# A change to a kernel

A Trainium2 kernel in Tile. Each change is traced through the code before it is run; then its result is given, and at the end why.

## The inputs

From the reference program:

~~~python
D_MODEL = 1024
BATCH = 1
SEQ = 1024
DEPTH = 1
GM_WIDTH = D_MODEL
GM_GROUPS = 8
GM_GROUP_DIM = GM_WIDTH // GM_GROUPS
GM_CHUNK = 128
SSM_D_INNER = 2 * D_MODEL
SSM_HEAD_DIM = 64
SSM_HEADS = SSM_D_INNER // SSM_HEAD_DIM
SSM_GROUPS = 8
SSM_HEADS_PER_GROUP = SSM_HEADS // SSM_GROUPS
SSM_STATE = 128
SSM_CONV = 4
SSM_CHUNK = 128
SSM_CONV_DIM = SSM_D_INNER + 2 * SSM_GROUPS * SSM_STATE
N_BRANCH = 2
SPLITS = (
    GM_WIDTH,
    2 * GM_WIDTH,
    3 * GM_WIDTH,
    3 * GM_WIDTH + SSM_D_INNER,
    3 * GM_WIDTH + SSM_D_INNER + SSM_CONV_DIM,
    3 * GM_WIDTH + SSM_D_INNER + SSM_CONV_DIM + SSM_HEADS,
    3 * GM_WIDTH + SSM_D_INNER + SSM_CONV_DIM + SSM_HEADS + D_MODEL,
)
N_IN = 3 * GM_WIDTH + SSM_D_INNER + SSM_CONV_DIM + SSM_HEADS + N_BRANCH * D_MODEL
EPS = 1e-6
kernel_name = "hybrid_gmlp_ssd_gated_merge"
_drawn_inputs = setup_inputs
def setup_inputs(seed: int = 0) -> dict:
    key = jax.random.key(seed)
    ks = jax.random.split(key, 24)
    nrm = jax.random.normal
    L, D = DEPTH, D_MODEL
    dt0 = jnp.exp(jax.random.uniform(ks[10], (L, SSM_HEADS), minval=np.log(1e-3), maxval=np.log(1e-1)))
    return {
        "x": nrm(ks[0], (BATCH, SEQ, D), jnp.float32),
        "c": nrm(ks[1], (BATCH, D), jnp.float32),
        "ada_w": nrm(ks[2], (L, D, 3 * D), jnp.float32) * D ** -0.5,
        "ada_b": 0.01 * nrm(ks[3], (L, 3 * D), jnp.float32),
        "norm_w": 1.0 + 0.1 * nrm(ks[4], (L, D), jnp.float32),
        "w_in": nrm(ks[5], (L, D, N_IN), jnp.float32) * D ** -0.5,
        "gm_ln_w": 1.0 + 0.1 * nrm(ks[6], (L, GM_WIDTH), jnp.float32),
        "gm_ln_b": 0.01 * nrm(ks[7], (L, GM_WIDTH), jnp.float32),
        "gm_ws": nrm(ks[8], (L, GM_GROUPS, GM_CHUNK, GM_CHUNK), jnp.float32) * GM_CHUNK ** -0.5,
        "gm_bs": 1.0 + 0.1 * nrm(ks[9], (L, GM_GROUPS, GM_CHUNK), jnp.float32),
        "conv_w": nrm(ks[11], (L, SSM_CONV, SSM_CONV_DIM), jnp.float32) * SSM_CONV ** -0.5,
        "conv_b": 0.01 * nrm(ks[12], (L, SSM_CONV_DIM), jnp.float32),
        "dt_bias": dt0 + jnp.log(-jnp.expm1(-dt0)),
        "a_log": jnp.log(jax.random.uniform(ks[13], (L, SSM_HEADS), minval=1.0, maxval=16.0)),
        "d_skip": 1.0 + 0.1 * nrm(ks[14], (L, SSM_HEADS), jnp.float32),
        "ssm_norm_w": 1.0 + 0.1 * nrm(ks[15], (L, SSM_D_INNER), jnp.float32),
        "w_proj_a": nrm(ks[16], (L, GM_WIDTH, D), jnp.float32) * GM_WIDTH ** -0.5,
        "w_proj_b": nrm(ks[17], (L, SSM_D_INNER, D), jnp.float32) * SSM_D_INNER ** -0.5,
        "w_out": nrm(ks[18], (L, D, D), jnp.float32) * D ** -0.5,
        "final_norm_w": 1.0 + 0.1 * nrm(ks[19], (D,), jnp.float32),
    }
def setup_inputs(seed=0):
    import zlib
    import numpy as np
    out = dict(_drawn_inputs(seed))
    spreads = {}
    factors = {'ada_b': 5.493,
     'gm_ln_w': 3.422,
     'gm_ln_b': 39.527,
     'conv_b': 24.003,
     'd_skip': 20.294,
     'gm_bs': 2.72}
    for name, (base, spread) in spreads.items():
        noise = np.random.default_rng([zlib.crc32(name.encode()), seed]).standard_normal(out[name].shape)
        drawn = base * np.exp(spread * noise) if base else spread * noise
        out[name] = __import__('jax').numpy.asarray(drawn.astype(out[name].dtype))
    for name, factor in factors.items():
        out[name] = (out[name] * factor).astype(out[name].dtype)
    return out
~~~

## The kernel

This version passes the check below. Parts that the changes do not touch are left out, as marked.

~~~python
from contextlib import ExitStack
import concourse.bass as bass
import concourse.tile as tile
from concourse import mybir
from concourse._compat import with_exitstack
from concourse.masks import make_identity
F32 = mybir.dt.float32
F32R = mybir.dt.float32r
I32 = mybir.dt.int32
AF = mybir.ActivationFunctionType
ALU = mybir.AluOpType
PSUM = bass.MemoryType.PSUM
# ... lines 13 to 35 left out
):
# ... lines 37 to 83 left out
    def rsqrt(dst, v, tmp):
        V.tensor_scalar(dst.bitcast(I32), v.bitcast(I32), -0.5, float(0x5F3759DF),
                        op0=ALU.mult, op1=ALU.add)
        for _ in range(3):
# ... lines 88 to 108 left out
    hpool = tc.tile_pool(name="hpool", bufs=1, reuse_waits="tile")
# ... lines 110 to 131 left out
    w4 = [w4p, 6]
    def wide(name, dt=F32):
        return w4[0].tile([P, S], dt, name=name, tag="w4", bufs=w4[1])
    with tc.tile_pool(name="p0", bufs=1, reuse_waits="tile") as p0:
# ... lines 136 to 192 left out
        def warm(n):
            for _ in range(n):
# ... lines 195 to 223 left out
        def transposes(n, h):
            k = KS[n]
            px = pxs[n, h] if n + h == 0 else ax(f"px{n}_{h}", "px")
# ... lines 227 to 287 left out
        def squares(a, b):
# ... lines 289 to 318 left out
        for _ in range(6):
# ... lines 320 to 341 left out
        for _ in range(2):
# ... lines 343 to 348 left out
        for _ in start:
# ... lines 350 to 386 left out
        for n in range(1, KT):
            todo = prepare(n + 1) if n + 1 < KT else {}
            for at, _ in enumerate(first_products(n), 1):
# ... lines 390 to 416 left out
        at = 0
# ... lines 418 to 440 left out
        return psum.tile([P, 512], F32, name=name, tag="bk", bufs=6)
    tasks = []
    slot = [0]
    def later(delay, f, *a):
        tasks.append((slot[0] + delay, f, a))
# ... lines 446 to 451 left out
    def wt(name, tag, bufs, dt=F32R):
# ... lines 453 to 484 left out
    def pair(name, ops, done1, done2, after=None, whole=False):
        keep = pin if name in first_c1 and not p2r else lambda i: i
        after = after or (lambda n: None)
# ... lines 488 to 496 left out
        c1 = first_c1.pop(name) if name in first_c1 else wide(f"c1{name}")
        out(A.copy, c1[:, 0:512], px)
        after(0)
        py = bank(f"y{name}")
# ... lines 501 to 505 left out
        if pending:
            pending.pop()()
# ... lines 508 to 706 left out
    def wb_parts(i, name, at, n, t):
        hl = pre.tile([P, n, 2, 2 * P], F32R, name=f"{name}{at}_{i}", tag=name)
# ... lines 709 to 717 left out
    def wb_sums(i):
        raw = wbr.pop(i)
# ... lines 720 to 726 left out
    def v_block():
        V_OPS = (("p1", "b11", "x"), ("p5", "t1", "y"), ("p6", "t2", "x"), ("p3", "b22", "y"), ("p7", "t3", "x"),
                 ("p2", "b21", "y"), ("p4", "t4", "x"))
        units = [(nm, k) for nm, _, _ in V_OPS for k in range(4)]
        kept, wops, pair_of = {}, {}, {}
        early = 6
        def quadrant(nm, k):
            r, c = {"11": (0, 0), "21": (0, 1), "22": (4, 1), "12": (4, 0)}[nm]
            w = wt(f"av{nm}_{k}", "ws", 8, F32)
# ... lines 736 to 742 left out
        def operands(u):
            nm, k = units[u]
            q = pair_of.pop(u)
# ... lines 746 to 753 left out
            elif nm == "p3":
                t = kept.pop(k)
# ... lines 756 to 764 left out
        live, loaded = [0], [0]
        def ahead():
            while loaded[0] < len(units) and live[0] + (2 if units[loaded[0]][0] in ("p5", "p7") else 1) <= 8:
# ... lines 768 to 807 left out
        for u, (nm, k) in enumerate(units):
            _, bn, pn = V_OPS[u // 4]
# ... lines 810 to 822 left out
            if u:
                wops.pop(u)
# ... lines 825 to 850 left out
    def mix(g):
        vn = vns.pop(g)
        ya = wide(f"ya{g}")
        gs = slice(g * P, (g + 1) * P)
        for q in range(2):
            pm = bank(f"mix{g}_{q}")
# ... lines 857 to 910 left out
    for g in range(NG):
        jobs.append(convs.pop(0))
        jobs.append((f"uz{g}", COL_ZG + g * P, COL_U + g * P, zg_done(g), u_done(g), g))
    light = [p for q in zip(light, gpairs[:5] + [None] * 3) for p in q if p]
    while convs:
        jobs.append(convs.pop(0))
        for _ in range(1 if len(convs) in (1, 4, 7) else 2):
            jobs.append(light.pop(0))
    tail = gpairs[5:]
    def fac(t, g, s):
        return t.rearrange("p (c h) -> p c h", h=NH)[:, 2 * s : 2 * s + 2, HPG * g : HPG * (g + 1)]
    NSET = 5
    nstep = [0]
    work, last, posts = [], {}, []
    def link(key, f):
        if key in last:
            with tc.issue_after(last[key]):
                i = f()
        else:
            i = f()
        last[key] = i.ins
        return i
    def beside_step():
        for w in work:
            if w[0] <= slot[0]:
                work.remove(w)
                w[1](*w[2:])
                return
    class Group:
        def __init__(self, g):
            self.g, self.pre, self.st, self.yz, self.y = g, {}, None, {}, {}
        def fetch(self, s):
            g, nm = self.g, f"{self.g}_{s}"
            n = nstep[0] % NSET
            nstep[0] += 1
            pool, b = (p2r, 2) if n < 2 else (p2q, NSET - 2)
            dcy = pool.tile([P, HPG, 2, P], F32, name=f"dcy{nm}", tag="dcy", bufs=b)
            load(dcy.rearrange("p h i l -> p (h i l)"),
                 acs_d[g, s].rearrange("h t -> (h t)").unsqueeze(0).to_broadcast([P, HPG * 256]))
            sl = pool.tile([P, 6, 256], F32, name=f"sl{nm}", tag="sl", bufs=b)
            load(sl, s_d[g][:, s])
            if n < 2:
                ea = p2r.tile([P, 2, 256], F32, name=f"ea{nm}", tag="ea", bufs=2)
            else:
                ea = turn(ea_r, f"ea{nm}", F32).rearrange("p (j t) -> p j t", j=2)
            self.pre[s] = (sl, dcy, ea)
        def mask(self, s):
            sl, dcy, ea = self.pre[s]
            for hh in range(2):
                link("A", lambda: A.activation(ea[hh * HD : (hh + 1) * HD],
                                               dcy.rearrange("p (j e) i l -> p e j (i l)", e=2)[hh * HD : (hh + 1) * HD, hh],
                                               AF.Exp))
            d8 = dcy.rearrange("p h i l -> p (h i) l")
            link("G", lambda: G.affine_select(out=d8, in_=d8, compare_op=ALU.is_ge, fill=-1e30, base=0,
                                pattern=[[0, 2 * HPG], [1, P]], channel_multiplier=-1))
        def decay(self, s):
            dcy, sub = self.pre[s][1], fac(nacs, self.g, s)
            for i in range(2):
                for h in range(HPG):
                    link("A", lambda: A.activation(dcy[:, h, i, :], dcy[:, h, i, :], AF.Exp,
                                                   bias=sub[:, i, h : h + 1]))
        def prep(self, s):
            g, nm = self.g, f"{self.g}_{s}"
            sl, dcy, ea = self.pre[s]
            px, pc = bank(f"px{nm}"), bank(f"pc{nm}")
            for i in range(2):
                tsl = slice(i * P, (i + 1) * P)
                mm(pc[:, i * P : (i + 1) * P], sl[:, 1, tsl], sl[:, 0, tsl])
                tp(pc[:, 256 + i * P : 256 + (i + 1) * P], sl[:, 1, tsl], ident)
                tp(px[:, i * 256 : i * 256 + P], sl[:, 2, tsl], ident)
                tp(px[:, i * 256 + P : i * 256 + 256], sl[:, 3, tsl], ident)
            x4 = px.rearrange("p (i h w) -> p i h w", i=2, h=HPG)
            xs = []
            d3 = dcy.rearrange("p h i l -> p h (i l)")
            link("V", lambda: V.tensor_tensor(d3, d3, pc[:, 0:256].unsqueeze(1).to_broadcast([P, HPG, 256]), op=ALU.mult))
            for v, f in (("xd", dthq), ("xe", dde)):
                t = p2x.tile([P, 512], F32, name=f"{v}{nm}", tag=v, bufs=3)
                link("V", lambda: V.tensor_tensor(t.rearrange("p (i h w) -> p i h w", i=2, h=HPG), x4,
                                    fac(f, g, s).unsqueeze(3).to_broadcast([P, 2, HPG, HD]), op=ALU.mult))
                xs.append(t)
            bn = p2x.tile([P, 256], F32, name=f"bn{nm}", tag="bn", bufs=3)
            link("A", lambda: A.copy(bn, pc[:, 256:512]))
            self.pre[s] = (sl, dcy, bn, xs[0], xs[1], ea)
        def front(self, s):
            g, nm = self.g, f"{self.g}_{s}"
            sl, dcy, bn, xd, xe, ea = self.pre[s]
            yi = bank(f"yi{nm}")
            for i in range(2):
                for h in range(HPG):
                    j, hh = h // 2, h % 2
                    mm(yi[hh * HD : (hh + 1) * HD, j * 256 + i * P : j * 256 + (i + 1) * P],
                       xd[:, i * 256 + h * HD : i * 256 + (h + 1) * HD], dcy[:, h, i, :])
            while posts:
                p, q, sq = posts.pop(0)
                p.post2(q, sq)
            sp = bank(f"sp{nm}")
            two = s < NCH // 2 - 1
            self.sts = [self.st]
            for i in range(2 if two else 1):
                mm(sp[:, i * 256 : (i + 1) * 256], bn[:, i * P : (i + 1) * P], xe[:, i * 256 : (i + 1) * 256])
            self.add_state(s, 0, sp)
            if two:
                self.mul_state(s, 1)
            y1 = turn(y1_r, f"y1{nm}", F32).rearrange("p (j t) -> p j t", j=2)
            for j in range(2):
                link("V", lambda: V.scalar_tensor_tensor(y1[:, j], sl[:, 2 + j], dskt[:, 2 * g + j : 2 * g + j + 1],
                                           yi[:, j * 256 : (j + 1) * 256], op0=ALU.mult, op1=ALU.add))
            self.y[s] = y1
            if two:
                self.add_state(s, 1, sp)
        def mul_state(self, s, i):
            n = order.index((self.g, s))
            self.next = (st1[n % 2], st2[n % 3])[i]
            if self.st is not None:
                v3 = lambda t: t.rearrange("p (h w) -> p h w", h=HPG)
                link("G", lambda: G.tensor_mul(v3(self.next), v3(self.st),
                                 fac(cd, self.g, s)[:, i].unsqueeze(2).to_broadcast([P, HPG, HD])))
        def add_state(self, s, i, sp):
            if self.st is None:
                self.mul_state(s, i)
                link("V", lambda: V.tensor_copy(self.next, sp[:, 0:256]))
            else:
                link("V", lambda: V.tensor_add(self.next, self.next, sp[:, i * 256 : (i + 1) * 256]))
            self.st = self.next
            self.sts.append(self.st)
        def back(self, s):
            sl = self.pre[s][0]
            yn = bank(f"yn{self.g}_{s}")
            for i in range(2):
                if self.sts[i] is not None:
                    for j in range(2):
                        mm(yn[:, j * 256 + i * P : j * 256 + (i + 1) * P], self.sts[i][:, j * P : (j + 1) * P],
                           sl[:, 0, i * P : (i + 1) * P])
            self.evacuate(s, self.y.pop(s), yn)
            if s % 2:
                self.post(s // 2)
        def evacuate(self, s, y1, yn):
            g, nm = self.g, f"{self.g}_{s}"
            sl, ea = self.pre[s][0], self.pre[s][5]
            if s % 2 == 0:
                self.yz[s // 2] = p2r.tile([P, 2, 512], F32, name=f"yz{nm}", tag="w4", bufs=4)
            yz = self.yz[s // 2][:, :, (s % 2) * 256 : (s % 2 + 1) * 256]
            m = turn(ym_r, f"ym{nm}", F32).rearrange("p (j t) -> p j t", j=2)
            t0 = 0 if s else P
            link("V", lambda: V.tensor_tensor(m[:, :, t0:], yn.rearrange("p (j l) -> p j l", j=2)[:, :, t0:], ea[:, :, t0:],
                                op=ALU.mult))
            link("G", lambda: G.tensor_add(y1[:, :, t0:], y1[:, :, t0:], m[:, :, t0:]))
            link("G", lambda: G.tensor_mul(yz, y1, sl[:, 4:6]))
        def post(self, q):
            g = self.g
            for j in range(2):
                store(yb_d[2 * g + j][:, q * 512 : (q + 1) * 512], self.yz[q][:, j])
            yz = self.yz[q]
            if g < NG - 2 or q == 0:
                later(8, self.squares, q, [yz[:, j] for j in range(2)])
            else:
                later(3, self.late_squares)
        def late_squares(self):
            self.late = [turn(r, f"lq{self.g}{j}", F32) for j, r in enumerate((ym_r, y1_r))]
            for j in range(2):
                link("A", lambda: A.activation(self.late[j], self.yz[1][:, j], AF.Square))
            later(1, self.late_sum)
        def late_sum(self):
            link("G", lambda: G.tensor_add(self.late[0], self.late[0], self.late[1]))
        def squares(self, q, sq):
            for j in range(2):
                link("A", lambda: A.activation(sq[j], sq[j], AF.Square))
            work.append((slot[0] + 3, self.sum, q, sq))
        def sum(self, q, sq):
            link("G", lambda: G.tensor_add(sq[0], sq[0], sq[1]))
            later(2, posts.append, (self, q, sq[:1]))
        def post2(self, q, sq):
            g = self.g
            late = g >= NG - 2 and q
            pq, row = rows_bank[0](f"pq{g}_{q}"), (cwt, tri)[g % 2]
            for i in range(4):
                mm(pq[32 * i : 32 * i + 32, 0:P], ones[:, 0:32], sq[0][:, i * P : (i + 1) * P])
            keep = pin if late else lambda i: i
            with tc.high_priority():
                keep(V.tensor_scalar(row, pq[:, 0:P], 1.0 / 256, EPS, op0=ALU.mult, op1=ALU.add))
            keep((nc.gpsimd if late else nc.scalar).dma_start(ms_d[g][:, q * 512 : (q + 1) * 512].rearrange("o (i p) -> (o i) p", p=P),
                                     row[0:P:32, :]))
            if q == 1 and not late:
                later(3, self.post3)
        def columns(self):
            return ssq[:, self.g * NCH : (self.g + 1) * NCH]
        def post3(self):
            load(self.columns(), ms_d[self.g].rearrange("o (p c) -> (o p) c", p=P))
            if self.g < NG - 2:
                work.append((slot[0] + 3, self.root))
        def root(self):
            f = lambda: G.tensor_tensor(self.columns(), self.columns(), nhalf, op=ALU.pow)
            if self.g < NG - 2:
                link("G", f)
                later(3, self.post4)
            else:
                f()
        def post4(self):
            store(rs_d[self.g].rearrange("o (p c) -> (o p) c", p=P), self.columns())
    groups = [Group(g) for g in range(NG)]
    rows_bank = [bank]
    order = [(2 * r + j, s) for r in range(NG // 2) for s in range(4) for j in range(2)]
    done_f, done_m, done_d = [0], [0], [0]
    def fetch(n):
        while done_f[0] < min(n, len(order)):
            g, s = order[done_f[0]]
            groups[g].fetch(s)
            done_f[0] += 1
    def masks(n):
        while done_m[0] < min(n, len(order)):
            g, s = order[done_m[0]]
            groups[g].mask(s)
            done_m[0] += 1
    def decays(n):
        while done_d[0] < min(n, len(order)):
            g, s = order[done_d[0]]
            groups[g].decay(s)
            done_d[0] += 1
    def start_ssd():
        fetch(2)
        for n in range(2):
            later(3 + 5 * n, masks, n + 1)
            later(4 + 5 * n, decays, n + 1)
            g, s = order[n]
            later(13 + n, groups[g].prep, s)
    def stats():
        v_stats()
        mix_load(0)
    later(216, dt_part1)
    later(25, small_parameters)
    later(30, mix_weights)
    for k in range(KT):
        later(68 + 10 * k, gate_part, [k])
    yas, was, war, ya_raw, ya_tags = [], {}, {}, {}, {}
    room = [f"{nm}{v}{k}" for nm in BN for v in "hl" for k in range(4)]
    def take(name, tag=None, dt=F32R):
        return hp.tile([P, 512], dt, name=name, tag=tag or room.pop(0))
    def ring(n):
        return [room.pop(0) for _ in range(n)], [0]
    def turn(r, name, dt=F32R):
        tags, at = r
        at[0] += 1
        return take(name, tags[(at[0] - 1) % len(tags)], dt)
    def ya_load(k):
        ya_tags[k] = tags = [room.pop(0) for _ in range(4)]
# ... lines 1156 to 1166 left out
    def wa_load(dd):
        war[dd] = []
        for i in range(2):
            wr = turn(war_r[0], f"wa{dd}_{i}", F32)
# ... lines 1171 to 1173 left out
    def wa_block(dd):
        was[dd] = []
        for i, wr in enumerate(war.pop(dd)):
            wh, wl = turn(wah_r[0], f"wah{dd}_{i}"), turn(wal_r[0], f"wal{dd}_{i}")
# ... lines 1178 to 1183 left out
    def beside(n):
# ... lines 1185 to 1187 left out
        elif n == 1:
# ... lines 1189 to 1191 left out
            more = [room.pop(0) for _ in range(2)]
# ... lines 1193 to 1204 left out
    held = []
    NPRE = 16
    pre = None
    p2r = ps1 = psum = None
# ... lines 1209 to 1211 left out
        ps1 = tc.tile_pool(name="ps1", bufs=1, space=PSUM, reuse_waits="tile")
# ... lines 1213 to 1215 left out
    for n, (name, _, _, d1, d2, g) in enumerate(todo):
# ... lines 1217 to 1227 left out
        if n == len(jobs):
            while tasks:
# ... lines 1230 to 1233 left out
            p2rpool = tc.tile_pool(name="p2r", bufs=1, side="right", reuse_waits="tile")
            p2r = p2rpool.__enter__()
            w4[:] = [p2r, 4]
            first_c1[name] = wide(f"c1{name}")
        if n < len(todo) - 1:
            nxt = pair_weights(*todo[n + 1][:3])
        if n + 2 == len(todo):
            wspool.__exit__(None, None, None)
            p2xpool = tc.tile_pool(name="p2x", bufs=1, side="right", reuse_waits="tile")
            p2x = p2xpool.__enter__()
            start_ssd()
        if g is not None:
            later(1 if g else 3, mix, g)
            if g + 1 < NG:
                later(7, mix_load, g + 1)
        if n + 1 == len(todo):
            pair(name, ops, lambda t: held.append((d1, t)), lambda t: held.append((d2, t)), beside, True)
        else:
            pair(name, ops, d1, d2, None, n == len(jobs) - 1)
        ops = nxt
    wpool.__exit__(None, None, None)
    p2qpool = tc.tile_pool(name="p2q", bufs=1, side="right", reuse_waits="tile")
    p2q = p2qpool.__enter__()
    def proj_a():
        for dd in range(KT):
            if dd + 2 < KT:
                wa_load(dd + 2)
            ths, pms = [], []
            for h in range(2):
                th = turn(tha_r, f"tha{dd}_{h}", F32)
                load(th, th_d[dd * P : (dd + 1) * P, h * 512 : (h + 1) * 512])
                ths.append(th)
                pms.append(bank(f"pma{dd}_{h}"))
            for k in range(KT):
                wh, wl = was[dd][k // 4]
                yh, yl = yas[k]
                ks = slice(k % 4 * P, (k % 4 + 1) * P)
                for n, (lw, r) in enumerate(((wh, yh), (wh, yl), (wl, yh))):
                    for h in range(2):
                        mm(pms[h], lw[:, ks], r[h], k + n == 0, k == KT - 1 and n == 2)
                    yield
                if k == 1 and dd + 1 < KT:
                    wa_block(dd + 1)
                elif k == (3 if dd else 5) and dd + 1 < KT:
                    wa_lows(dd + 1)
            keep = pin if dd == KT - 1 else lambda i: i
            for h in range(2):
                keep(V.scalar_tensor_tensor(ths[h], ths[h], 1.0, pms[h], op0=ALU.add, op1=ALU.mult))
            for h in range(2):
                keep(nc.scalar.dma_start(mt_d[dd][:, h * 512 : (h + 1) * 512], ths[h]))
    for r in (war_r, wah_r, wal_r):
        r[0][0].extend(room.pop(0) for _ in range(2))
    tha_r, ea_r, y1_r, ym_r = (ring(c) for c in (4, 3, 2, 2))
    st_tag = room.pop(0)
    st = take("st", st_tag, F32)
    st1 = [st[:, 0:256], st[:, 256:512]]
    st2 = [pool.tile([P, 256], F32, name=f"st2{i}", tag=f"st{i}") for i, pool in enumerate((p2x, p2q, p2q))]
    fetch(4)
    wa_load(1)
    fetch(5)
    while tasks:
        run_tasks()
    pairs_done.append("")
    for k in (6, 7):
        ya_operand(k)
    masks(3)
    decays(3)
    for f, t in held:
        f(t)
    masks(4)
    fill = proj_a()
    left = [3 * KT * KT]
    def draw(n):
        for _ in range(n):
            left[0] -= next(fill, 1) is None
    def item(f, s):
        with tc.high_priority():
            f(s)
        run_tasks()
    def ahead_of(n):
        with tc.high_priority():
            decays(n + 3)
            if n + 1 < len(order) and order[n + 1][1]:
                groups[order[n + 1][0]].mul_state(order[n + 1][1], 0)
            for _ in range(1 if n < 29 else 2):
                beside_step()
            masks(n + 4)
    def step(n, *fs):
        for f in fs:
            item(getattr(groups[order[n][0]], f), order[n][1])
    draw(6)
    for n in range(2):
        step(n, "front")
        ahead_of(n)
        draw(10)
    for n in range(len(order)):
        if n > 1:
            step(n, "front")
            ahead_of(n)
            draw(6 if n == 2 else 4 + n % 2)
        step(n, "back")
        if n == 1:
            draw(4)
        if n + 2 < len(order):
            step(n + 2, "prep")
        fetch(n + 6)
    while tasks or work or posts:
        draw(2)
        run_tasks()
        beside_step()
        while posts:
            p, q, sq = posts.pop(0)
            p.post2(q, sq)
    room.extend(ea_r[0] + [st_tag])
    room.extend(tag for k in range(KT - 2) for tag in ya_tags[k])
    def banks(name, c):
        return [psb.tile([P, 512], F32, name=f"{name}{j}", tag=f"b{c}{j}") for j in range(4)]
    big_r = [0]
    def big(name, dt=F32):
        pool, tag, b = ((p2r, "dcy", 2), (p2q, "dcy", 3), (p2q, "dcy", 3), (p2q, "dcy", 3), (p2r, "w4", 4),
                        (p2r, "w4", 4), (p2r, "dcy", 2), (p2r, "w4", 4), (p2r, "w4", 4))[big_r[0] % 9]
        big_r[0] += 1
        return pool.tile([P, S], dt, name=name, tag=tag, bufs=b)
    tags_of = {}
    def slot_tile(name, dt=F32):
        tag = room.pop(0)
        t = hp.tile([P, 512], dt, name=name, tag=tag)
        tags_of[name] = tag
        return t
    def give(name):
        room.append(tags_of.pop(name))
    n_gate = [0]
    def gate_slot(name):
        n_gate[0] += 1
        pool, tag, b = ((p2r, "ea", 2), (p2x, "xe", 3), (p2x, "xd", 3), (p2x, "xe", 3), (p2x, "xd", 3), (p2x, "xe", 3),
                        (p2x, "xd", 3), (p2r, "ea", 2))[n_gate[0] % 8]
        return pool.tile([P, 512], F32, name=name, tag=tag, bufs=b)
    first, rest = room[:3], room[10:21]
    del room[10:21], room[:3]
    rb_r, bh_r, bl_r = ((first[:n] + [rest.pop(0) for _ in range(c)], [0]) for n, c in ((3, 1), (0, 5), (0, 5)))
    room[:0] = war_r[0][0]
    yt, rbs = {}, {}
    def y_load(n, h):
        hs = slice(h * 512, (h + 1) * 512)
        if n % 2 == 0:
            rbs[n // 2, h] = rb = turn(rb_r, f"rb{n}_{h}", F32)
            load(rb, rs_d[n // 2][:, hs].to_broadcast([P, 512]))
        yt[n, h] = t = slot_tile(f"yn{n}_{h}")
        load(t, yb_d[n][:, hs])
    def y_norm(n, h):
        t = yt[n, h]
        f = lambda: V.scalar_tensor_tensor(t, t, snw[:, n : n + 1], rbs[n // 2, h], op0=ALU.mult, op1=ALU.mult)
        if n < 4 and h == 0:
            link("V", f)
        else:
            f()
    units = [(nm, k) for nm in ("p1", "p3", "p6", "p5", "p7", "p2", "p4") for k in range(KT)]
    aops, bops, raws = {}, {}, {}
    fresh = {"p1": (0, 0), "p3": (KT, 1), "p6": (0, 1), "p2": (KT, 0)}
    def loads(u):
        nm, k = units[u]
        if nm in fresh:
            n, h = fresh[nm]
            y_load(n + k, h)
        aops[u] = t = big(f"{nm}a{k}", F32R).rearrange("p (v c) -> p v c", v=2)
        if nm in WB:
            load(f32(t), wb_d[k][:, WB[nm]])
        else:
# ... lines 1402 to 1404 left out
    def operands(u):
# ... lines 1406 to 1425 left out
        if nm not in WB:
            a, raw = aops[u], raws.pop(u)
# ... lines 1428 to 1439 left out
    def multiply(u, ps):
        nm, k = units[u]
        first = nm in ("p1", "p5", "p2", "p3")
        a, (bh, bl) = aops.pop(u), bops.pop(u)
# ... lines 1444 to 1449 left out
    def gate_load(b, h):
        hs = slice(h * 512, (h + 1) * 512)
        th, ma = gate_slot(f"tg{b}_{h}"), gate_slot(f"ma{b}_{h}")
# ... lines 1453 to 1456 left out
    def place(name):
        if not places and m_sl:
            pool, b = m_sl.pop(0)
            t = pool.tile([P, 3, 512], F32R, name=f"m{name}", tag="sl", bufs=b)
            places.extend(t[:, i] for i in range(3))
        return (places.pop(0), None) if places else (slot_tile(name, F32R), name)
# ... lines 1463 to 1470 left out
    def split(nm, j, last=True):
        t, name = raw.pop((nm, j)) if last else raw[nm, j]
# ... lines 1473 to 1479 left out
    def merged(b, h, c, name):
        th, ma = gates.pop((b, h))
# ... lines 1482 to 1491 left out
        elif nm == "a11":
            split(nm, j, False)
            raw["s3", j] = raw.pop(("a21", j))
            s3 = raw["s3", j][0]
            V.tensor_sub(s3, dst, s3)
            raw["s2", j] = raw.pop(("a11", j))
# ... lines 1498 to 1506 left out
    def wo_split(nm, j):
        hi, t = place(f"wh{nm}{j}"), wor.pop((nm, j))
# ... lines 1509 to 1522 left out
    groups[6].post2(1, groups[6].late[:1])
    for u in range(LOAD):
# ... lines 1525 to 1527 left out
        if u == 3:
            draw(left[0] - 3)
            groups[7].post2(1, groups[7].late[:1])
    draw(left[0] + 1)
    room.extend(tag for k in (KT - 2, KT - 1) for tag in ya_tags[k])
    for tags, _ in (wah_r[0], wal_r[0], tha_r):
# ... lines 1534 to 1542 left out
    for u, (nm, k) in enumerate(units):
# ... lines 1544 to 1552 left out
        if nm == "p1" and k == 2:
            for tags, _ in (y1_r, ym_r):
# ... lines 1555 to 1569 left out
        if nm in ("p7", "p2", "p4") and k % 2 == (nm != "p4"):
            merged(*more.pop(0))
        if k == KT - 1:
            for j in range(4):
                with tc.high_priority():
                    if nm in ("p1", "p3", "p5"):
                        t = slot_tile(f"{nm}_{j}")
# ... lines 1577 to 1593 left out
    def inv_root(n, w):
# ... lines 1595 to 1599 left out
        for _ in range(3):
# ... lines 1601 to 1610 left out
    def used(nm, bn, j):
        for p in freed.pop((nm, j)) + opb.pop((bn, j)):
# ... lines 1613 to 1749 left out
~~~

## The check

Each version is built for the chip and then run in the instruction-level simulator with its race detector on. The run must end, and the outputs must be finite and agree with the reference within bounds. A version can fail by a data race, a semaphore race, a deadlock, NaN or inf, wrong values, a read of memory that it has not written, or a refusal by the build. The simulator fills memory that was never written with NaN and refuses most reads of bytes that still belong to an earlier tile. Tile gives a tile its slot at its first write; tiles of one tag take their slots in the order in which the code first writes them, while other ready work may be reordered; a deadlock over slots is found when the kernel is built.

## Change 1, to the kernel above

~~~diff
--- before.py
+++ after.py
@@ -1000,9 +1000,9 @@
                     j, hh = h // 2, h % 2
                     mm(yi[hh * HD : (hh + 1) * HD, j * 256 + i * P : j * 256 + (i + 1) * P],
                        xd[:, i * 256 + h * HD : i * 256 + (h + 1) * HD], dcy[:, h, i, :])
-            while posts:
-                p, q, sq = posts.pop(0)
-                p.post2(q, sq)
+            while len(posts) > 1:
+                for p, q, sq in (posts.pop(0), posts.pop(0)):
+                    p.post2(q, sq)
             sp = bank(f"sp{nm}")
             two = s < NCH // 2 - 1
             self.sts = [self.st]
~~~

### Trace

1. The diff has one hunk, in `Group.front`. The old loop drained `posts` one entry at a time. The new one takes entries only in twos, while `len(posts) > 1`. `post2` reads `sq` (half of a `yz` tile, tag "w4", bufs=4), takes a bank, writes `cwt` or `tri`, stores a row to `ms_d`, and for q == 1 queues `post3`.

2. Legality and lost entries. The tuple evaluates both pops left to right, and the guard ensures two entries, so neither fails. A leftover meets `while posts: p, q, sq = posts.pop(0)` after the steps. No statistic is lost, and operands and shapes are unchanged. The only effect is lateness.

3. Who waits for a late `post2`? `yz` is allocated in `evacuate` at even s, from four slots. The creation order is (0,0), (1,0), (0,1), (1,1), (2,0) and so on, at steps n = 0, 1, 4, 5, 8, 9, 12, 13, 16, 17. Each reuses the slot of the tile four back. The tile of (g,q) is released only after the matmuls of `post2`, which read `sq[0]`.

4. Timing. The body of `run_tasks` is left out. Its use with `slot[0] + delay` is read as one slot per `item`, with due tasks run. Relative slots at n >= 2 are then front 3n+1, back 3n+2, prep 3n+3. `post` in back(2) sees slot 7, so squares are due at 15 (prep 4). The work is due at 18 and taken by `beside_step` after front 6 (slot 19). The append is due at 21 (prep 6). Entry (0,0) is therefore present at front 7 and (1,0) at front 8.

5. First trip: front 7 holds one entry and skips, and front 8 drains both. `yz`(2,0) is first written in back 8, after front 8. This closes with no step to spare. Entries (0,1) and (1,1) arrive for fronts 11 and 12; both drain at front 12, and (2,1) is written in back 12. That closes too.

6. Do the roots disturb the next pair? Before the change, `post3` of group 0 ran at slot 36 and that of group 1 at 39, so root 0 was taken at n=13. The sum of (2,0) went at 14, root 1 at 15 and the sum of (3,0) at 16. Entry (3,0) drained at front 17, just before `yz`(5,0) in back 17. The old code fits.

7. After the change both `post3` calls fall at slot 39, so both roots are due at 42, with the sum of (2,0) ahead of them. `beside_step` takes one item per step for n < 29: n=13 nothing, n=14 sum (2,0), n=15 root 0, n=16 root 1, n=17 sum (3,0). Entry (2,0) is ready at front 15 but alone at 15, 16 and 17. Entry (3,0) arrives at prep 17, so both drain at front 18.

8. Middle trip, back 16: `G.tensor_mul(yz, y1, sl[:, 4:6])` is the first write of `yz`(4,0). It needs the slot of (2,0), whose last reader is now written in front 18. Can the scheduler pull that matmul forward? The G chain is fixed by `link`. In front 17 (group 5, s=0), `self.mul_state(s, 1)` is a G operation behind the blocked multiply. `add_state(s, 1, sp)` on V waits for it, and V's chain then holds `evacuate` of 17 and the multiplies of prep 19.

9. Is there a bank for `pq`? First writes of tag "bk" keep code order. Ahead of `pq` in the code stand sp17, yn17, px19, pc19 and yi18. The first four cannot be released, because their V readers are behind the blocked add. The reader of yi18 is later still on V. `proj_a` also keeps two `pma` banks open between `draw` calls. If each of these takes a `bk` slot, that is seven banks before `pq`, against `bufs=6`, so the matmul cannot overtake. The loop is then: `yz`(4,0) waits for (2,0), which waits for `pq`, then for V, then for G, then for the `yz`(4,0) write.

10. Other places. `cwt`/`tri` rows and `ms_d` keep traced dependencies, so lateness brings no race there. `groups[6]` and `groups[7]` with q=1 use `late_squares` and do not enter `posts`.

11. Weighing: the result is unchanged arithmetically, and no unordered access appears. The fault met first is the slot cycle over tag "w4" at step 16, found at build. A remaining doubt is the unseen body of `run_tasks`. The forecast is a deadlock.

Verdict before the run: it deadlocks (chance of passing: 15 in 100).

### Result

The version deadlocked.

~~~text
DeadlockException: Deadlock detected!
Tile wah7_1_10663 (needed by I-10665, InstTensorCopy from kernel.py::1178) is waiting for a slot of tag 'b21h3' of pool 'hpool' (bufs=1); all of that tag's slots are held by wah5_1_9758.
Tile sl7_2_10364 (needed by I-10365, InstDMACopy from kernel.py::72) is waiting for a slot of tag 'sl' of pool 'p2q' (bufs=3); all of that tag's slots are held by sl6_0_9960, sl6_2_10289, sl7_1_10211.
Tile yz6_0_10338 (needed by I-10342, InstTensorTensor from kernel.py::1058) is waiting for a slot of tag 'w4' of pool 'p2r' (bufs=4); all of that tag's slots are held by yz4_0_9686, yz4_2_10022, yz5_0_9768, yz5_2_10114.
Tile pq4_0_10452 (needed by I-10453, InstMatmult from kernel.py::66) is waiting for a slot of tag 'bk' of pool 'ps1' (bufs=6); all of that tag's slots are held by pc7_1_10420, pma5_0_10101, pma5_1_10104, sp7_0_10376, yi6_1_10443, yn7_0_10411.
If the tiles on a line above must be live at the same time, raise bufs= for their tag or give some of them another tag.
  line 1745, in kernel: with _tile.TileContext(nc, schedule_with_timeline_sim=True) as tc:
~~~

## Why change 1 failed

Another version passed the same check. Against the failing version:

~~~diff
--- before.py
+++ after.py
@@ -1000,9 +1000,9 @@
                     j, hh = h // 2, h % 2
                     mm(yi[hh * HD : (hh + 1) * HD, j * 256 + i * P : j * 256 + (i + 1) * P],
                        xd[:, i * 256 + h * HD : i * 256 + (h + 1) * HD], dcy[:, h, i, :])
-            while len(posts) > 1:
-                for p, q, sq in (posts.pop(0), posts.pop(0)):
-                    p.post2(q, sq)
+            while posts:
+                p, q, sq = posts.pop(0)
+                p.post2(q, sq)
             sp = bank(f"sp{nm}")
             two = s < NCH // 2 - 1
             self.sts = [self.st]
@@ -1062,7 +1062,7 @@
                 store(yb_d[2 * g + j][:, q * 512 : (q + 1) * 512], self.yz[q][:, j])
             yz = self.yz[q]
             if g < NG - 2 or q == 0:
-                later(8, self.squares, q, [yz[:, j] for j in range(2)])
+                later(8 - 3 * (g % 2), self.squares, q, [yz[:, j] for j in range(2)])
             else:
                 later(3, self.late_squares)
         def late_squares(self):
@@ -1315,7 +1315,7 @@
             decays(n + 3)
             if n + 1 < len(order) and order[n + 1][1]:
                 groups[order[n + 1][0]].mul_state(order[n + 1][1], 0)
-            for _ in range(1 if n < 29 else 2):
+            for _ in range(2):
                 beside_step()
             masks(n + 4)
     def step(n, *fs):
~~~

The build reports a cycle over slots. In `front`, `while len(posts) > 1:` holds a lone entry until a second arrives. `post2` contains the last read of a `yz` half, so the `w4` slot stays taken.

Order of events, with `run_tasks` (left out) taken as one slot per `item`: `yz4_0` is posted at n=18 and its entry is ready for front 23. The entry of `yz5_0` comes only for front 26, because at one `beside_step` per step its sum queues behind two roots. `pq4_0` is therefore written after `yi6_1`, as the message's bank list confirms.

`yz6_0` is first written in back 24 and needs one of four `w4` slots, all held by `yz4_0`, `yz4_2`, `yz5_0` and `yz5_2`. `pq4_0` could free one, but all six `bk` banks are held, among them `sp7_0` and `yn7_0`. Likely their V readers wait, through `link`, on the G operation `mul_state(s, 1)` of group 7, which is chained behind the blocked `tensor_mul` into `yz6_0`. Slots of one tag go in code order, from the stated rules of Tile.

`while posts:` with a single pop cures it: by the same count `pq4_0` then falls in front 23, before back 24. The passing version also shortens the delay of `squares` for odd groups and calls `beside_step` twice at every step, but the kernel at the top passes without either, so the loop alone makes the fault. The `wah7_1` and `sl7_2` lines are likely consequences.

On a chip. The build stops while the instructions are being ordered, so no program exists and nothing reaches a chip.

The trace in hindsight. The forecast was right. Steps 7 to 9 decided it: roots delay the second entry, `pq` lands two fronts after the next `yz` write, and the G and V chains with full banks stop it moving forward.

Step 11 is false in "at step 16": the message has `yz6_0` waiting, which is n=24, with `yz4_0` already in a slot. So step 9's "the matmul cannot overtake" did not hold for `yz`(4,0); the printed lines do not show why. The count of step 7, moved eight steps later, gives front 26, where `pq4_0` stands.

Step 9 also counts px19 as held, while the message lists no `px7_1`; its list is one longer than the six reported. In code order `px7_1` is written before `yi6_1`, so its absence is not explained by the V chain of steps 8 and 9, and that link of the cycle stays an inference. Steps 4 to 7 rest on the left-out `run_tasks`.

To carry over. When a change delays the last reader of a ring tile, count the step of that read against the step at which the ring wraps, queued side work included. If the read comes later in code, check whether its own bank can be had while the wrapped write is blocked.
